# A change to a kernel

A Trainium2 kernel in raw Bass. Each change is traced through the code before it is run; then its result is given, and at the end why.

## The inputs

From the reference program:

~~~python
D_MODEL = 1024
BATCH = 1
SEQ = 512
DEPTH = 2
DEC_BATCH = 8
DEC_SEQ = 1
PAST_LEN = 2048
PAGE_SIZE = 128
N_A = DEPTH // 2
N_B = DEPTH - N_A
RWKV_HEAD = 64
RWKV_H = D_MODEL // RWKV_HEAD
DECAY_LORA = 64
AAA_LORA = 64
N_MIX = 6
GN_EPS = 64e-5
MLA_H = 8
QK_NOPE = 128
QK_ROPE = 64
V_HEAD = 128
Q_LORA = 384
KV_LORA = 256
ROPE_THETA = 10000.0
ATTN_SCALE = (QK_NOPE + QK_ROPE) ** -0.5
Q_BLOCK = 128
EPS = 1e-6
kernel_name = "yoco_rwkv7_mla_step"
_drawn_inputs = setup_inputs
def setup_inputs(seed: int = 0) -> dict:
    key = jax.random.key(seed)
    ks = iter(jax.random.split(key, 64))
    def nrm(shape, scale=1.0):
        return jax.random.normal(next(ks), shape, jnp.float32) * scale
    D = D_MODEL
    n_pages = PAST_LEN // PAGE_SIZE
    n_used = DEC_BATCH * n_pages
    n_phys = n_used + n_used // 4
    page_table = jax.random.permutation(next(ks), n_phys)[:n_used].reshape(DEC_BATCH, n_pages).astype(jnp.int32)
    H, K = RWKV_H, RWKV_HEAD
    return {
        "x_prompt": nrm((BATCH, SEQ, D)),
        "x_sample": nrm((DEC_BATCH, DEC_SEQ, D)),
        "c_prompt": nrm((BATCH, D)),
        "c_sample": nrm((DEC_BATCH, D)),
        "state_wkv": nrm((N_A, DEC_BATCH, H, K, K), 0.3),
        "state_shift": nrm((N_A, DEC_BATCH, D)),
        "cache_kv_latent": nrm((n_phys, PAGE_SIZE, KV_LORA)),
        "cache_k_rope": nrm((n_phys, PAGE_SIZE, QK_ROPE)),
        "page_table": page_table,
        "ada_w": nrm((DEPTH, D, 3 * D), 0.5 * D ** -0.5),
        "ada_b": nrm((DEPTH, 3 * D), 0.02),
        "norm_pre": 1.0 + nrm((DEPTH, D), 0.02),
        "norm_post": 1.0 + nrm((DEPTH, D), 0.02),
        "a_mu": jax.random.uniform(next(ks), (N_A, N_MIX, D), jnp.float32),
        "a_w_in": nrm((N_A, 4, D, D), D ** -0.5),
        "a_w0": -2.0 + nrm((N_A, D), 0.5),
        "a_w1": nrm((N_A, D, DECAY_LORA), D ** -0.5),
        "a_w2": nrm((N_A, DECAY_LORA, D), 0.5 * DECAY_LORA ** -0.5),
        "a_a0": nrm((N_A, D), 0.3),
        "a_a1": nrm((N_A, D, AAA_LORA), D ** -0.5),
        "a_a2": nrm((N_A, AAA_LORA, D), 0.5 * AAA_LORA ** -0.5),
        "a_k_k": 0.85 + nrm((N_A, D), 0.02),
        "a_k_a": 1.0 + nrm((N_A, D), 0.02),
        "a_r_k": nrm((N_A, H, K), 0.1),
        "a_gn_w": 1.0 + nrm((N_A, D), 0.02),
        "a_gn_b": nrm((N_A, D), 0.02),
        "a_w_out": nrm((N_A, D, D), D ** -0.5),
        "kv_ada_w": nrm((D, 2 * D), 0.5 * D ** -0.5),
        "kv_ada_b": nrm((2 * D,), 0.02),
        "kv_norm": 1.0 + nrm((D,), 0.02),
        "kv_w_a": nrm((D, KV_LORA + QK_ROPE), D ** -0.5),
        "kv_a_norm": 1.0 + nrm((KV_LORA,), 0.02),
        "kv_w_b": nrm((KV_LORA, MLA_H, QK_NOPE + V_HEAD), KV_LORA ** -0.5),
        "b_w_in": nrm((N_B, D, Q_LORA + MLA_H * V_HEAD), D ** -0.5),
        "b_q_norm": 1.0 + nrm((N_B, Q_LORA), 0.02),
        "b_w_q": nrm((N_B, Q_LORA, MLA_H, QK_NOPE + QK_ROPE), Q_LORA ** -0.5),
        "b_w_out": nrm((N_B, MLA_H * V_HEAD, D), (MLA_H * V_HEAD) ** -0.5),
    }
def setup_inputs(seed=0):
    import zlib
    import numpy as np
    out = dict(_drawn_inputs(seed))
    spreads = {}
    factors = {'norm_post': 4.63, 'a_gn_w': 6.062, 'a_gn_b': 6.429, 'kv_norm': 3.155, 'b_q_norm': 6.515}
    for name, (base, spread) in spreads.items():
        noise = np.random.default_rng([zlib.crc32(name.encode()), seed]).standard_normal(out[name].shape)
        drawn = base * np.exp(spread * noise) if base else spread * noise
        out[name] = __import__('jax').numpy.asarray(drawn.astype(out[name].dtype))
    for name, factor in factors.items():
        out[name] = (out[name] * factor).astype(out[name].dtype)
    return out
~~~

## The kernel

This version passes the check below. Parts that the changes do not touch are left out, as marked.

~~~python
from contextlib import ExitStack
import numpy as np
import concourse.bass as bass
from concourse import mybir
F32 = mybir.dt.float32
I32 = mybir.dt.int32
ALU = mybir.AluOpType
ACT = mybir.ActivationFunctionType
AX_X = mybir.AxisListType.X
P = 128
D = 1024
KT = D // P
T = 512
NS = 8
N = T + NS
HALF = N // 2
HD = 64
PAIRS = D // P
# ... lines 19 to 40 left out
(V_PRE0, V_PRE1, V_POST0, V_POST1, V_MU, V_W0, V_A0, V_KK, V_KA, V_RK, V_GNW, V_GNB, V_KVN) = (
    0, 1, 2, 3, 4, 10, 11, 12, 13, 14, 15, 16, 17)
NVEC = 18
ADA_COLS = 512
ADA_GROUPS = 8 * D // ADA_COLS
ADA_MT = ADA_COLS // P
MOD_TILES = 8 * KT
M_SH0, M_SC0, M_G0, M_SH1, M_SC1, M_G1, M_SHK, M_SCK = (KT * i for i in range(8))
E05 = float(np.exp(np.float32(-0.5)))
ADA_FIRST = 4
ADA_PAIRS = PAIRS
# ... lines 52 to 54 left out
def build(nc, d, o):
    ctx = ExitStack()
    with ctx:
        def sb(name, shape, dt=F32):
            return ctx.enter_context(nc.sbuf_tensor(name, shape, dt))
        def sem(name):
            return ctx.enter_context(nc.semaphore(name))
        ring = sb("ring", [P, 3, 4096])
        R0 = sb("R0", [P, KT, N])
        R1 = sb("R1", [P, KT, N])
        R2 = sb("R2", [P, KT, N])
        XM = sb("XM", [P, 4, KT, N])
        vecs = sb("vecs", [P, NVEC, KT])
        ident = sb("ident", [P, P])
        ones = sb("ones", [P, P])
        cT = sb("cT", [P, KT, 1 + NS])
        adab = sb("adab", [P, MOD_TILES])
        mod = sb("mod", [P, MOD_TILES, 1 + NS])
        A0 = sb("A0", [P, KT, 1 + NS])
        decbuf = sb("decbuf", [P, 8, PAIRS, NS])
# ... lines 75 to 84 left out
        cutX = cutter(ring[:, 2, :], 4096)
        cut0 = cutter(R0[:, :, :].rearrange("p a b -> p (a b)"), KT * N)
        cut2 = cutter(R2[:, :, :].rearrange("p a b -> p (a b)"), KT * N)
# ... lines 88 to 110 left out
        wa = cut0(2 * N).rearrange("p (a n) -> p a n", a=2)
        sg, aT = wa[:, 0, :], wa[:, 1, :]
        cum, cumx = cut2(N), sg
        ecum, einv = cut0(N), cut2(N)
        kkT, sqk = cut2(N), cut2(N)
        tmb = sqk
# ... lines 117 to 122 stand in the diff
        shin = ring[:, 2, KT * P:KT * P + KT * NS].rearrange("p (k n) -> p k n", k=KT)
        shout = ring[:, 2, 1200:1200 + KT * (1 + NS)].rearrange("p (k n) -> p k n", k=KT)
        pj = ctx.enter_context(nc.psum_tensor("pj", [P, 2, 2, 512], F32))
        bk = ctx.enter_context(nc.psum_tensor("bk", [P, 4, 512], F32))
        pjs = [pj[:, s, :, 0:HALF] for s in range(2)]
        def two(ap):
            return ap.rearrange("p (a n) -> p a n", a=2)
        Sd = XM[:, 0, :, :].rearrange("p k n -> p (k n)")[:, 0:HD * HD].rearrange("p (i j) -> p i j", i=HD)
        Wd1 = XM[:, 1, :, :].rearrange("p k n -> p (k n)")[:, 0:HD * HD].rearrange("p (i j) -> p i j", i=HD)
        Wd2 = XM[:, 2, :, :].rearrange("p k n -> p (k n)")[:, 0:HD * HD].rearrange("p (i j) -> p i j", i=HD)
        Y = XM[:, 3, :, :]
        GATE = XM[:, 3, :, :]
        HN = XM[:, 1, :, :]
        HK = XM[:, 2, :, :]
        H1 = XM[:, 0, :, :]
        SQ = R2[:, :, :]
        QN = XM[:, 2, :, :]
        R2g = R2[:, :, :].rearrange("p a b -> p (a b)")
        QP = R2g[:, 0:4 * N].rearrange("p (i n) -> p i n", i=4)
        UV = R2g[:, 4 * N:4 * N + 2048].rearrange("p (a e) -> p a e", a=2)
        KN = XM[:, 1, :, :].rearrange("p k n -> p (k n)")[:, 0:H * T].rearrange("p (h t) -> p h t", h=H)
        VN = XM[:, 0, :, :].rearrange("p k n -> p (k n)")[:, 0:TT * D].rearrange("p (t e) -> p t e", t=TT)
# ... lines 145 to 181 left out
        R1g = R1[:, :, :].rearrange("p a b -> p (a b)")
        CKg = [R1g[:, 0:4096], ring[:, 0, :], ring[:, 1, :]]
        CRg = [ring[:, 2, i * 1024:(i + 1) * 1024] for i in range(3)]
# ... lines 185 to 187 left out
        KC = [x.rearrange("p (a k) -> p a k", a=2) for x in (ring[:, 2, 3072:4096], qag[:, 0:1024])]
        KR = [decbuf[:, :, :, :].rearrange("p a b c -> p (a b c)")[0:ROPE], qag[0:ROPE, 1024:1536]]
        WO = [ring[:, 1, :], R1g[:, 0:4096]]
        ptab = sb("ptab", [P, NS], I32)
        pidx = sb("pidx", [P, NS], I32)
        prow = sb("prow", [P, 1])
        s_const = sem("constants_loaded")
        s_mask = sem("masks_loaded")
# ... lines 196 to 201 stand in the diff
        s_sq = sem("squares_ready")
        s_ss = sem("square_sums_done")
        s_ms = sem("mean_squares_ready")
        s_rstd = sem("rstd_ready")
        s_xm = sem("mixed_input_ready")
        s_l1 = sem("lora1_loaded")
        s_hid = sem("lora_hidden_products")
        s_hida = sem("lora_hidden_by_act")
        s_hidr = sem("lora_hidden_ready")
        s_shout = sem("shift_rows_ready")
# ... lines 212 to 310 left out
        LATE = ADA_FIRST + ADA_PAIRS
        stream = [("ada", LATE), ("w_out", 0), ("w_out", 1), ("ada", LATE + 1), ("ada", LATE + 2), ("ada", LATE + 3), ("kv_w_a", 0),
                  ("b_w_in", 0), ("b_w_in", 1), ("b_w_in", 2), ("w_q", 0), ("w_q", 1), ("uk", 0)]
        SI = {key: n for n, key in enumerate(stream)}
# ... lines 315 to 322 left out
        def used(n):
            name, g = stream[n]
            if name == "ada":
# ... lines 326 to 331 left out
            def mark(ins, s=None):
                s = own if s is None else s
                count[id(s)] = count.get(id(s), 0) + 1
                ins.then_inc(s, 1)
                return s, count[id(s)]
            def then(ins, s=None):
                eng.wait_ge(*mark(ins, s))
            return then, mark
        def store_state(sp, m):
            sp.wait_ge(s_Soa, m + 1)
            for h in range(2):
# ... lines 343 to 353 stand in the diff
            def pair_weights(m):
                sp.dma_start(ring[:, m % 2, :], d["w_in"][m]).then_inc(s_pw[m % 2], 16)
                sp.dma_start(lora2[:, m % 2, :], d["lora2"][m]).then_inc(s_pw[m % 2], 16)
            def ada_group(j):
                sp.dma_start(ring[:, j % 2, :], d["ada"][ADA_FIRST + j]).then_inc(s_adl[j % 2], 16)
            def load(n):
                name, g = stream[n]
                src = d[name][g]
                sp.dma_start(ring[:, n % 3, 0:src.shape[1]], src).then_inc(s_w[n % 3], 16)
            for m in range(2):
                sp.wait_ge(s_ada_mm, ADA_FIRST - 1 + m)
                pair_weights(m)
            for m in range(PAIRS):
                if m == PAIRS - 1:
                    load(0)
                sp.wait_ge(s_pjm, NUSE * m + U_G + 1)
                ada_group(m)
                if m == PAIRS - 1:
                    sp.dma_start(Sd, d["Sd"]).then_inc(s_sd, 16)
                sp.wait_ge(s_ada_mm, ADA_FIRST + m + 1)
                if m + 2 < PAIRS:
                    pair_weights(m + 2)
                if m == PAIRS - 1:
                    load(1)
                store_state(sp, m)
            sp.wait_ge(s_yT, PAIRS)
            sp.wait_ge(s_pp, 3 * PAIRS)
            sp.wait_ge(s_pa, 4 * PAIRS)
            load(2)
            sp.dma_start(R0[:, :, :], d["xT"]).then_inc(s_xr, 16)
            for name, dst in (("cosT", cosT), ("sinT", sinT), ("cosN", cosN), ("sinN", sinN), ("kvg", kvg),
                              ("qng", qng), ("causal", causal)):
                sp.dma_start(dst, d[name]).then_inc(s_cb, 16)
            sp.wait_ge(s_dd, 4)
            sp.dma_start(o["wkv_s"], Sd).then_inc(s_dso, 16)
            for n in range(3, len(stream)):
                sp.wait_ge(*used(n - 3))
                load(n)
            sp.wait_ge(s_kvn, 5)
            for n in range(NS):
                if n >= 1:
                    sp.wait_ge(s_dv, n)
                sp.dma_start(ckr[0:1, :], kvn[n:n + 1, TT, 0:KVL]).then_inc(s_ckr, 16)
                if n >= NS - 2:
                    i = n - (NS - 2)
                    sp.dma_start(WO[i], d["b_w_out"][i]).then_inc(s_bw[i], 16)
            for k in range(0, KT, 2):
                sp.wait_ge(s_res, KT + k + 2)
                sp.dma_start(o["y"][:, k:k + 2, :], R0[:, k:k + 2, :]).then_inc(s_y, 16)
            sp.wait_ge(s_y, 16 * KT // 2)
            sp.wait_ge(s_Sst, 32 * PAIRS)
            sp.wait_ge(s_store, 16)
            sp.wait_ge(s_dso, 16)
            sp.wait_ge(s_kvo, 160)
        @block.scalar
        def _(act):
            then, mark = counter(act, s_act)
            A = nc.scalar.activation
            nc.scalar.preload_act_table_set("natural_log_exp_and_others")
            for name, dst in (("scanm", scanm), ("maskM", maskM), ("lowm", lowm), ("lv1", lv1), ("lvm", lvm),
                              ("id64", id64), ("bones", bones)):
                act.dma_start(dst, d[name]).then_inc(s_mask, 16)
            act.dma_start(lora1, d["lora1"]).then_inc(s_l1, 16)
# ... lines 417 to 427 stand in the diff
            then(A(two(lhid)[0:LORA], pjs[0][0:LORA], ACT.Exp, scale=2.0))
            then(A(lhid[0:LORA], lhid[0:LORA], ACT.Ln, bias=1.0))
            mark(A(lhid[0:LORA], lhid[0:LORA], ACT.Exp, scale=-1.0), s_hida)
            act.wait_ge(s_hid, 2)
            mark(A(two(lhid)[LORA:P], pjs[1][LORA:P], ACT.Identity), s_hida)
            def prep(m, part):
                v = m % 2
                if part == "r":
                    act.wait_ge(s_pjm, NUSE * m + U_R + 1)
                    if m >= 1:
                        act.wait_ge(s_pd, 5 * m)
                        act.wait_ge(s_pp, 3 * m)
                    if m >= 2:
                        act.wait_ge(s_yT, m - 1)
                    mark(A(two(rT), pjs[0], ACT.Identity), s_ra)
                if part == "k":
                    act.wait_ge(s_pjm, NUSE * m + U_K + 1)
                    mark(A(two(kT), pjs[1], ACT.Identity))
                    mark(A(two(sqk), pjs[1], ACT.Square, scale=vecs[:, V_KK, m:m + 1]), s_ra)
                if part == "v":
                    act.wait_ge(s_pjm, NUSE * m + U_V + 1)
                    mark(A(two(vT), pjs[0], ACT.Identity), s_ra)
                if part == "g":
                    act.wait_ge(s_pjm, NUSE * m + U_G + 1)
                    then(A(two(gT[v]), pjs[1], ACT.Exp, scale=-1.0))
                    then(A(gT[v], gT[v], ACT.Ln, bias=1.0))
                    mark(A(gT[v], gT[v], ACT.Exp, scale=-1.0), s_pa)
                if part == "wa":
# ... lines 456 to 458 left out
                    mark(A(two(sg), pjs[0], ACT.Exp, scale=-1.0, bias=nw0[:, m:m + 1]), s_ra)
                    act.wait_ge(s_pjm, NUSE * m + U_A + 1)
                    then(A(two(aT), pjs[1], ACT.Exp, scale=-1.0, bias=na0[:, m:m + 1]), s_ra)
                    then(A(wa, wa, ACT.Ln, bias=1.0))
                    mark(A(wa, wa, ACT.Exp, scale=-1.0), s_pa)
                if part == "kk":
                    act.wait_ge(s_rd, 3 * m + 1)
                    then(A(sqk, sqk, ACT.Ln))
                    mark(A(sqk, sqk, ACT.Exp, scale=-0.5), s_pa)
                if part == "cum":
                    act.wait_ge(s_pd, 5 * m + 1)
                    mark(A(ecum, cum, ACT.Exp, scale=-E05))
                    mark(A(einv, cum, ACT.Exp, scale=E05))
                    mark(A(cumx, cumx, ACT.Exp, scale=-E05), s_pa)
                if part == "tv":
                    act.wait_ge(s_pjm, NUSE * m + U_TV + 1)
                    act.wait_ge(s_zero, 1)
                    mark(A(Vx[v].rearrange("p c (h x) -> p c h x", x=HD)[:, :, 0:3:2, :],
                           pj[:, 0, 0, :].rearrange("p (c h x) -> p c h x", c=TT, h=2), ACT.Identity), s_ra)
                if part == "tb":
                    act.wait_ge(s_pjm, NUSE * m + U_TB + 1)
                    mark(A(BK[v].rearrange("p a c j -> p a (c j)"), pj[:, 1, :, :], ACT.Identity), s_ra)
            def scan(m, ch):
# ... lines 482 to 486 left out
                mark(A(rhs[pr], bk[pr, 3, 0:P], ACT.Copy, scale=-1.0), s_sce)
                act.wait_ge(s_sc, n + 2)
                mark(A(SAx[pr].rearrange("p (h x) -> p h x", x=HD)[:, 0:3:2, :],
                       bk[pr, 0, 0:P].rearrange("p (h x) -> p h x", h=2), ACT.Identity), s_sce)
            def norm(m):
                act.wait_ge(s_sc, 4 * NCH * (m + 1))
                mark(A(yc, bk[:, 2, :], ACT.Identity), s_gna)
                act.wait_ge(s_ada_mm, ADA_FIRST + m + 1)
                mark(A(adarow, pj[0:9, 0, 1, :], ACT.Identity), s_adr)
                act.wait_ge(s_So, m + 1)
                mark(A(Sout, bk[:, 3, 0:P], ACT.Identity), s_Soa)
# ... lines 498 to 500 left out
                then(A(ysq, bk[:, 1, :], ACT.Ln, scale=1.0 / HD, bias=GN_EPS))
                mark(A(ysq, ysq, ACT.Exp, scale=-0.5), s_gna)
            for part in ("r", "k", "wa", "v", "kk", "cum", "g", "tv", "tb"):
                prep(0, part)
            for m in range(PAIRS):
                more = m + 1 < PAIRS
                if more:
                    for part in ("r", "k", "wa", "v"):
                        prep(m + 1, part)
                for ch in range(NCH):
                    scan(m, ch)
                    if more and ch == 1:
                        prep(m + 1, "kk")
                    if more and ch == 2:
                        prep(m + 1, "cum")
                    if more and ch == 3:
                        prep(m + 1, "g")
                    if more and ch == 6:
                        prep(m + 1, "tv")
                norm(m)
                if more:
                    prep(m + 1, "tb")
            act.wait_ge(s_yT, PAIRS)
            act.wait_ge(s_pp, 3 * PAIRS)
            act.wait_ge(s_Sst, 32 * PAIRS)
            def ada_rows(i):
                act.wait_ge(s_wu, i + 1)
                mark(A(laterow, bk[0:9, 0, :], ACT.Identity), s_lr)
            def ada_tiles(i):
                act.wait_ge(s_lt, i + 1)
                for t in range(ADA_MT):
                    n = ADA_MT * (LATE + i) + t
                    mark(A(mod[:, n, :], bk[:, 1, 9 * t:9 * t + 9], ACT.Identity, bias=adab[:, n:n + 1]), s_adb)
            act.wait_ge(s_dt, 1)
            mark(A(dturn[0:HD, 0:4, :], pj[0:HD, 0, 0, :].rearrange("p (q j) -> p q j", q=4), ACT.Identity))
            then(A(dturn[0:HD, 4:6, :], pj[0:HD, 0, 1, 0:256].rearrange("p (q j) -> p q j", q=2), ACT.Identity), s_dta)
# ... lines 537 to 590 left out
            for k in range(KT):
                mark(A(H1[:, k, 0:T], HN[:, k, 0:T], ACT.Identity, scale=A0[:, k, 0:1], bias=mod[:, M_SH1 + k, 0:1]), s_hha)
            for t in range(5):
# ... lines 594 to 598 left out
                mark(A(kss[0:n, 1:2], kss[0:n, 1:2], ACT.Exp, scale=-0.5), s_kvr)
                act.wait_ge(s_kvt, t + 1)
                mark(A(ckvT[:, :, t * P:t * P + n], bk[:, 2, 0:2 * n].rearrange("p (a n) -> p a n", a=2), ACT.Identity))
                mark(A(kpeT[:, t * P:t * P + n], bk[:, 2, 2 * n:3 * n], ACT.Identity), s_kvs)
# ... lines 603 to 605 left out
            for t in range(QT + KT):
                act.wait_ge(s_bm, t + 1)
                if t < QT:
                    mark(A(two(SQ[:, t, :]), pjs[t % 2], ACT.Square), s_nq)
                    mark(A(two(qa[:, t, :]), pjs[t % 2], ACT.Identity), s_ba)
                else:
                    g = GATE[:, t - QT, :]
                    then(A(two(g), pjs[t % 2], ACT.Exp, scale=-1.0))
                    then(A(g, g, ACT.Ln, bias=1.0))
                    mark(A(g, g, ACT.Exp, scale=-1.0), s_ba)
# ... lines 616 to 618 left out
            for t in range(H):
                act.wait_ge(s_bm, B_Q + t + 1)
                mark(A(two(QN[:, t, :]), pjs[(B_Q + t) % 2], ACT.Identity), s_ba)
# ... lines 622 to 625 left out
            for t in range(H):
                act.wait_ge(s_bm, base + t + 1)
                mark(A(KN[:, t, :], bk[:, t % 2, :], ACT.Identity), s_ba)
            for t in range(2 * TT):
                act.wait_ge(s_bm, base + H + t + 1)
                mark(A(VN[:, t // 2, (t % 2) * 512:(t % 2) * 512 + 512], bk[:, t % 2, :], ACT.Identity), s_ba)
            act.wait_ge(s_bm, base + H + 2 * TT + 1)
            mark(A(qlat, bk[:, 2, 0:2 * H * NS].rearrange("p (a h s) -> p a h s", a=2, h=H), ACT.Identity), s_ba)
            def row_exp(n):
# ... lines 635 to 637 left out
                mark(A(PN[:, 0:w], bk[:, 0, 0:w], ACT.Exp, scale=SCALE, bias=nmx[:, 0:1], accum_out=den[:, 0:1]), s_sa1)
            def rows_turned(n):
# ... lines 640 to 642 left out
                mark(A(PTb[:, 0:n % TT + 1, :], bk[:, 1, 0:w].rearrange("p (b q) -> p b q", q=P), ACT.Identity), s_pa1)
            def cache_turned(n):
# ... lines 645 to 647 left out
                mark(A(KC[n % 2], pj[:, 0, :, :], ACT.Identity), s_kta)
            def decode_exp(s):
                act.wait_ge(s_dsd, s + 1)
                mark(A(drow, drow, ACT.Exp, scale=SCALE, bias=dnm, accum_out=dden), s_dsa)
            def weights_turned(s):
                act.wait_ge(s_dpt, s + 1)
                act.wait_ge(s_dv, s)
                mark(A(prT[:, 0:NPAGES, :], bk[:, 3, 0:P].rearrange("p (g h) -> p g h", h=H), ACT.Identity))
                mark(A(prT[0:1, NPAGES, :], bk[0:1, 3, P:P + H], ACT.Identity), s_dpa)
# ... lines 657 to 673 left out
            out_tile(1, SPL)
            out_rows_turned(1)
            for t in range(SPL + 1, KT):
                out_tile(1, t)
            rstd(st)
        @block.tensor
# ... lines 680 to 695 stand in the diff
                        for a in range(2):
# ... lines 697 to 702 stand in the diff
                for k in range(KT):
                    for a in range(2):
                        last = mm(pj[e * LORA:(e + 1) * LORA, e, a, 0:HALF], lora1[:, k, e * LORA:(e + 1) * LORA],
                                  XM[:, e, k, a * HALF:(a + 1) * HALF], start=(k == 0), stop=(k == KT - 1))
                last.then_inc(s_hid, 1)
            def project(m, e, k0=0, k1=KT):
# ... lines 709 to 715 stand in the diff
                            pe.wait_ge(s_ada_out, ADA_FIRST + m - 1)
                        if m >= 1:
                            pe.wait_ge(s_ra, 7 * m - 1)
                        else:
                            pe.wait_ge(s_hida, 2)
                    if e == 1 and m >= 1:
# ... lines 722 to 726 left out
                w = ring[:, m % 2, :].rearrange("p (e k c) -> p e k c", e=4, k=KT)
                for k in range(k0, k1):
                    for a in range(2):
                        last = mm(pj[:, s, a, 0:HALF], w[:, e, k, :], XM[:, e, k, a * HALF:(a + 1) * HALF],
# ... lines 731 to 753 left out
            def turn_v(m):
                pe.wait_ge(s_rd, 3 * m + 1)
                for t in range(TT):
                    last = tr(pj[:, 0, 0, t * P:(t + 1) * P], vT[:, t * P:(t + 1) * P], ident[:, :])
                last.then_inc(s_pjm, 1)
            def turn_bk(m):
                pe.wait_ge(s_pd, 5 * m + 5)
                pe.wait_ge(s_rd, 3 * m + 3)
                for a, x in ((0, cum), (1, sqk)):
                    for t in range(TT):
                        last = tr(pj[:, 1, a, t * P:(t + 1) * P], x[:, t * P:(t + 1) * P], ident[:, :])
                last.then_inc(s_pjm, 1)
            def chunk_products(m, half):
# ... lines 767 to 774 left out
                for h in range(2):
                    r = slice(h * HD, (h + 1) * HD)
                    for u in range(4):
                        t, cp = 2 * half + u // 2, u % 2
                        ch = 2 * t + cp
                        for a, x in ((0, Bt), (1, Kt_)):
# ... lines 781 to 784 left out
            def plain_products(m):
                v = m % 2
                pe.wait_ge(s_Me, 5 * m + 4)
                for h in range(2):
                    r = slice(h * HD, (h + 1) * HD)
                    for ch in range(NCH):
                        t, cp = ch // 2, ch % 2
                        last = mm(bk[cp * C:(cp + 1) * C, h, t * C:(t + 1) * C], AR[v][r, ch, 0, :],
                                  Bt[r, ch * C:(ch + 1) * C], start=True, stop=True)
# ... lines 794 to 808 left out
            def ada_slice(m, k):
                if k == 0:
                    pe.wait_ge(s_adl[m % 2], 16 * (m // 2 + 1))
                    pe.wait_ge(s_rd, 3 * m + 4 if m + 1 < PAIRS else 3 * m + 3)
                    pe.wait_ge(s_ada_out, ADA_FIRST + m)
                w = ring[:, m % 2, :].rearrange("p (k e) -> p k e", k=KT)
                last = mm(pj[0:9, 0, 1, :], cT[:, k, :], w[:, k, :], start=(k == 0), stop=(k == KT - 1))
                if k == KT - 1:
                    last.then_inc(s_ada_mm, 1)
            def fill(m, ch, gap):
                if ch < 3 and m + 1 < PAIRS:
                    k = 2 + 2 * ch + gap
                    project(m + 1, 3, k, k + 1)
# ... lines 822 to 828 stand in the diff
            def scan(m, ch):
                v = m % 2
                t, cp = ch // 2, ch % 2
                pr = slice(cp * C, (cp + 1) * C)
                n = NCH * m + ch
# ... lines 834 to 859 left out
            def norm(m):
# ... lines 861 to 864 left out
                tr(bk[:, 3, 0:P], SS[0], ident[:, :]).then_inc(s_So, 1)
                if m + 1 < PAIRS:
# ... lines 867 to 881 left out
            for m in range(PAIRS):
                more = m + 1 < PAIRS
                chunk_products(m, 0)
                plain_products(m)
                if more:
                    project(m + 1, 0)
                for l in range(NLEV):
                    level_z(m, l)
                    if more:
# ... lines 891 to 902 left out
                for ch in range(NCH):
                    scan(m, ch)
                    if more and ch == 0:
                        head_sums(m + 1, 0)
                    if more and ch == 4:
                        turn_v(m + 1)
                    if more and ch == 5:
                        head_sums(m + 1, 1)
                norm(m)
                if more:
# ... lines 913 to 915 left out
            pe.wait_ge(s_yT, PAIRS)
            pe.wait_ge(s_Soa, PAIRS)
            pe.wait_ge(s_pp, 3 * PAIRS)
# ... lines 919 to 922 left out
            def ada(i):
                n = SI[("ada", LATE + i)]
                arrived(n)
                pe.wait_ge(s_lr, i)
                w = ring[:, n % 3, :].rearrange("p (k e) -> p k e", k=KT)
                for k in range(KT):
                    last = mm(bk[0:9, 0, :], cT[:, k, :], w[:, k, :], start=(k == 0), stop=(k == KT - 1))
                last.then_inc(s_wu, 1)
            def ada_turn(i):
                pe.wait_ge(s_lr, i + 1)
                pe.wait_ge(s_adb, ADA_MT * i)
# ... lines 934 to 989 left out
            tr(pj[:, 1, 1, 0:HD], ydt[0:HD, :], ident[0:HD, 0:HD]).then_inc(s_ydt, 1)
# ... lines 991 to 1151 left out
            def turn_weights(s):
                pe.wait_ge(s_dsa, s + 1)
                pe.wait_ge(s_dvd, s)
                for g in range(NPAGES):
                    tr(bk[:, 3, g * H:(g + 1) * H], drow[:, g * P:(g + 1) * P], ident[0:H, 0:H])
                tr(bk[0:1, 3, P:P + H], drow[:, PAST:PAST + 1], ident[0:H, 0:H]).then_inc(s_dpt, 1)
# ... lines 1158 to 1165 left out
            def turn_values(s):
# ... lines 1167 to 1169 left out
                for a in range(2):
                    last = tr(bk[:, 3, a * H:(a + 1) * H], dval[:, a * P:(a + 1) * P], ident[0:H, 0:H])
# ... lines 1172 to 1216 left out
        def _(pool):
            then, mark = counter(pool, s_pool)
            G = nc.gpsimd
            pool.wait_ge(s_const, 80)
            then(G.tensor_scalar(nw0, vecs[:, V_W0, :], -1.0, None, ALU.mult), s_zp)
            then(G.tensor_scalar(na0, vecs[:, V_A0, :], -1.0, None, ALU.mult), s_zp)
            then(G.tensor_scalar(omka, vecs[:, V_KA, :], -1.0, 1.0, ALU.mult, ALU.add), s_zp)
# ... lines 1224 to 1229 stand in the diff
                pool.wait_ge(s_pa, 4 * m + 1)
                if m >= 1:
                    pool.wait_ge(s_pd, 5 * m)
                    pool.wait_ge(s_rd, 3 * m)
                then(G.tensor_scalar(kmT, aT, col(V_KA), omka[:, m:m + 1], ALU.mult, ALU.add))
                pool.wait_ge(s_ra, 7 * m + 2)
                then(G.tensor_tensor(kmT, kmT, kT, ALU.mult), s_pp)
                pool.wait_ge(s_pd, 5 * m + 2)
                then(G.tensor_tensor(bT, kkT, aT, ALU.mult), s_pp)
                pool.wait_ge(s_pa, 4 * m + 4)
                pool.wait_ge(s_rd, 3 * m + 3)
                for q, x in enumerate((rT, kmT, vT, kkT, bT, ecum, bon[v], gT[v])):
                    last = G.tensor_copy(decbuf[:, q, m, :], x[:, T:N])
# ... lines 1243 to 1245 left out
            bi = lambda q: dq[:, q, :].unsqueeze(1).to_broadcast([P, HD, HD])
            bj = lambda x: x.unsqueeze(2).to_broadcast([P, HD, HD])
            pool.wait_ge(s_dq, 32)
            mark(G.tensor_tensor(Wd2, bj(dq[:, 2, :]), bi(1), ALU.mult), s_dp)
            pool.wait_ge(s_dd, 1)
            mark(G.tensor_tensor(Sd, Sd, bi(5), ALU.mult), s_dp)
            pool.wait_ge(s_pidx, 1)
            pool.wait_ge(s_bm, B_L + 1)
            def gather(s_):
                off = bass.IndirectOffsetOnAxis(ap=pidx[:, s_:s_ + 1], axis=0)
                G.indirect_dma_start(CKg[s_ % 3], None, d["cache_c"], off).then_inc(s_ck[s_ % 3], 16)
                G.indirect_dma_start(CRg[s_ % 3], None, d["cache_r"], off).then_inc(s_ck[s_ % 3], 16)
            for s_ in range(NS):
                if s_ >= 3:
                    pool.wait_ge(s_dv, s_ - 2)
                gather(s_)
        @block.vector
        def _(dve):
            then, mark = counter(dve, s_dve)
# ... lines 1265 to 1301 stand in the diff
                    if k < KT - 1:
                        mark(last)
                then(last, s_xm)
            dve.wait_ge(s_hida, 1)
            then(V.tensor_scalar(lhid[0:LORA], lhid[0:LORA], -2.0, 1.0, ALU.mult, ALU.add), s_hidr)
            def chunk(x, t0=0):
                return x[:, 0:T].rearrange("p (c t) -> p c t", c=NCH)
            def prep(m, part):
                v = m % 2
                col = lambda n: vecs[:, n, m:m + 1]
                if part == "g":
                    dve.wait_ge(s_pa, 4 * m + 4)
                    if m >= 1:
                        dve.wait_ge(s_pp, 3 * m)
                        dve.wait_ge(s_pjm, NUSE * m)
                    then(V.tensor_tensor(two(gT[v]), pjs[1], two(gT[v]), ALU.mult), s_rd)
                if part == "cum":
                    dve.wait_ge(s_pa, 4 * m + 1)
                    dve.wait_ge(s_mask, 112)
                    then(V.tensor_tensor_scan(cum, scanm, sg, 0.0, ALU.mult, ALU.add))
                    then(V.tensor_tensor(cumx, cum, sg, ALU.subtract), s_pd)
                if part == "ss":
                    dve.wait_ge(s_pjm, NUSE * m + U_SS + 1)
                    then(V.tensor_scalar(two(sqk), pjs[0], 1e-24, None, ALU.max), s_rd)
                if part == "kk":
                    dve.wait_ge(s_pa, 4 * m + 2)
                    then(V.scalar_tensor_tensor(kkT, kT, col(V_KK), sqk, ALU.mult, ALU.mult), s_pd)
                if part == "rk":
                    dve.wait_ge(s_pp, 3 * m + 1)
                    then(V.scalar_tensor_tensor(tmb, rT, col(V_RK), kmT, ALU.mult, ALU.mult), s_pd)
                if part == "bon":
                    dve.wait_ge(s_pjm, NUSE * m + U_BO + 1)
                    then(V.tensor_tensor(two(bon[v]), pjs[1], two(vT), ALU.mult), s_rd)
                if part == "ar":
                    dve.wait_ge(s_pa, 4 * m + 3)
                    then(V.tensor_tensor(AR[v][:, :, 0, :], chunk(kkT), chunk(cumx), ALU.mult))
                    then(V.tensor_tensor(AR[v][:, :, 1, :], chunk(rT), chunk(ecum), ALU.mult))
                    then(V.tensor_copy(pc[:, v, :], ecum[:, C - 1:T:C]))
                if part == "bt":
                    dve.wait_ge(s_pp, 3 * m + 2)
                    then(V.tensor_tensor(Bt, bT[:, 0:T], einv[:, 0:T], ALU.mult))
                    then(V.tensor_tensor(Kt_, kmT[:, 0:T], einv[:, 0:T], ALU.mult), s_pd)
                if part == "bh":
                    pcb = pc[:, v, :].unsqueeze(2).to_broadcast([P, NCH, C])
                    then(V.tensor_tensor(chunk(cum), chunk(Bt), pcb, ALU.mult))
                    then(V.tensor_tensor(chunk(sqk), chunk(Kt_), pcb, ALU.mult), s_pd)
            def masks(m):
                if m == 0:
                    dve.wait_ge(s_store, 16)
                for i, n in enumerate((2, 3, 0, 1)):
# ... lines 1352 to 1354 left out
                    then(V.tensor_tensor(MM[:, b0:b0 + 2, :, :].rearrange("p b q t -> p b (q t)"),
                                         bk[:, n, :].rearrange("p (b x) -> p b x", b=2),
                                         maskM.unsqueeze(1).to_broadcast([P, 2, 256]), ALU.mult), s_Me)
                dve.wait_ge(s_M, 5 * m + 5)
                then(V.tensor_tensor(Mab.rearrange("p (h b) t -> p h b t", h=2),
                                     bk[:, 0:2, 0:256].rearrange("p h (b t) -> p h b t", b=TT),
                                     lowm.unsqueeze(1).unsqueeze(1).to_broadcast([P, 2, TT, C]), ALU.mult), s_Me)
                idb = id64.unsqueeze(1).to_broadcast([P, BLK, C])
                for x, dst, a in ((MM[:, :, 0, :], Tt, 1), (Mab, Tm, 0)):
                    then(V.scalar_tensor_tensor(dst, x, -1.0, lv1[:, a, :].unsqueeze(1).to_broadcast([P, BLK, C]),
                                                ALU.mult, ALU.mult))
                    then(V.tensor_tensor(dst, dst, idb, ALU.add), s_Te if a else None)
            def level_z(m, l):
                dve.wait_ge(s_Z, NLEV * m + l + 1)
                then(V.tensor_tensor(Zt, bk[:, 0, :].rearrange("p (b t) -> p b t", b=BLK),
                                     lvm[:, l, :].unsqueeze(1).to_broadcast([P, BLK, C]), ALU.mult), s_Ze)
            def level_t(m, l):
                n = (2 * NLEV - 1) * m + 2 * l
                dve.wait_ge(s_T, n + 1)
                mark(V.tensor_tensor(Tt, Tt, bk[:, 2, :].rearrange("p (b t) -> p b t", b=BLK), ALU.subtract), s_Te)
                if l < NLEV - 1:
                    dve.wait_ge(s_T, n + 2)
                    mark(V.tensor_tensor(Tm, Tm, bk[:, 1, :].rearrange("p (b t) -> p b t", b=BLK), ALU.subtract))
            def scan(m, ch):
# ... lines 1379 to 1381 left out
                for h in range(2):
                    r = slice(h * HD, (h + 1) * HD)
                    last = V.scalar_tensor_tensor(SS[(ch + 1) % 2][r, r], SS[ch % 2][r, r], pc[r, v, ch:ch + 1],
                                                  bk[r, 1, r], ALU.mult, ALU.add)
                    if h == 0:
                        mark(last)
# ... lines 1388 to 1394 stand in the diff
                                     ALU.add), s_ada_out)
            def norm(m):
# ... lines 1397 to 1402 stand in the diff
                then(V.tensor_scalar(yc, yc, vecs[:, V_GNW, m:m + 1], vecs[:, V_GNB, m:m + 1], ALU.mult, ALU.add))
                then(V.tensor_tensor(yc, yc, bon[v][:, 0:T], ALU.add))
                then(V.tensor_tensor(R1[:, m, 0:T], yc, gT[v][:, 0:T], ALU.mult), s_yT)
            then(V.memset(SS[1], 0.0))
            for part in ("cum", "ss", "kk", "rk", "g", "ar", "bon", "bt", "bh"):
                prep(0, part)
            for m in range(PAIRS):
                more = m + 1 < PAIRS
# ... lines 1411 to 1415 left out
                    level_z(m, l)
                    level_t(m, l)
                if more:
                    prep(m + 1, "cum")
                for ch in range(NCH):
# ... lines 1421 to 1428 stand in the diff
            dve.wait_ge(s_pt, 32)
            then(V.tensor_scalar(pidx[:, :], ptab[:, :], 8.0, prow[:, 0:1], ALU.mult, ALU.add), s_pidx)
            dve.wait_ge(s_dq, 32)
            dve.wait_ge(s_sd, 16)
            then(V.tensor_tensor(Wd1, Sd, bi(3), ALU.mult), s_dd)
            then(V.tensor_reduce(sa, Wd1, AX_X, ALU.add))
            then(V.tensor_tensor(Wd1, bj(sa), bi(4), ALU.mult), s_dd)
            dve.wait_ge(s_dp, 1)
            then(V.tensor_tensor(Wd2, Wd2, Wd1, ALU.subtract), s_dd)
            dve.wait_ge(s_dp, 2)
            then(V.tensor_tensor(Sd, Sd, Wd2, ALU.add), s_dd)
            then(V.tensor_tensor(Wd1, Sd, bi(0), ALU.mult))
            then(V.tensor_reduce(yd, Wd1, AX_X, ALU.add))
# ... lines 1442 to 1444 left out
            then(V.tensor_scalar(yd, yd, bag[:, 0:1], rsd, ALU.subtract, ALU.mult), s_dd)
            dve.wait_ge(s_ydt, 1)
            r1d = R1[:, :, T:N]
            bc = lambda x: x.unsqueeze(2).to_broadcast([P, KT, NS])
            then(V.tensor_tensor(r1d, pj[:, 1, 1, 0:HD].rearrange("p (m s) -> p m s", m=PAIRS), bc(vecs[:, V_GNW, :]), ALU.mult))
            then(V.tensor_tensor(r1d, r1d, bc(vecs[:, V_GNB, :]), ALU.add))
            then(V.tensor_tensor(r1d, r1d, decbuf[:, 6, :, :], ALU.add))
            then(V.tensor_tensor(r1d, r1d, decbuf[:, 7, :, :], ALU.mult), s_r1)
            nn = [0]
            def mean(width):
                nn[0] += 1
                dve.wait_ge(s_ns, nn[0])
                mark(V.tensor_scalar(st[:, 0:T], bk[:, 2, :], 1.0 / width, EPS, ALU.mult, ALU.add))
                then(V.tensor_scalar(st[:, T:N], bk[:, 3, 0:NS], 1.0 / width, EPS, ALU.mult, ALU.add), s_nd)
                return nn[0]
            all_k = lambda x: x.unsqueeze(1).to_broadcast([P, KT, N])
            b9 = lambda x: x.unsqueeze(2).to_broadcast([P, KT, 9])
            def residual(layer, gate, post):
                n = mean(D)
                then(V.tensor_tensor(A0[:, :, :], mod[:, gate:gate + KT, :], b9(vecs[:, post, :]), ALU.mult))
                dve.wait_ge(s_na, n)
                dve.wait_ge(s_oa, KT * (layer + 1))
                yd_, sd_ = Y[:, :, T:N], st[:, T:N].unsqueeze(1).to_broadcast([P, KT, NS])
                then(V.tensor_tensor(yd_, yd_, sd_, ALU.mult))
                dve.wait_ge(s_xr, 16)
                then(V.tensor_tensor(yd_, yd_, A0[:, :, 1:9], ALU.mult))
                then(V.tensor_tensor(R0[:, :, T:N], R0[:, :, T:N], yd_, ALU.add))
                for k in range(KT):
                    then(V.tensor_tensor(Y[:, k, 0:T], Y[:, k, 0:T], st[:, 0:T], ALU.mult))
                    mark(V.scalar_tensor_tensor(R0[:, k, 0:T], Y[:, k, 0:T], A0[:, k, 0:1], R0[:, k, 0:T], ALU.mult, ALU.add), s_res)
# ... lines 1475 to 1478 left out
            then(V.tensor_tensor(HN, R0[:, :, :], all_k(st), ALU.mult))
            dve.wait_ge(s_adb, ADA_MT * NADA)
            for a, sc, g in ((A0, M_SC1, V_PRE1), (A1, M_SCK, V_KVN)):
                then(V.tensor_scalar(a[:, :, :], mod[:, sc:sc + KT, :], 1.0, None, ALU.add))
                then(V.tensor_tensor(a[:, :, :], a[:, :, :], b9(vecs[:, g, :]), ALU.mult), s_hh if a is A1 else None)
            for k in range(KT):
                mark(V.tensor_scalar(HK[:, k, 0:T], HN[:, k, 0:T], A1[:, k, 0:1], mod[:, M_SHK + k, 0:1], ALU.mult, ALU.add))
            dve.wait_ge(s_dso, 16)
            for x, a, sh, nm in ((H1, A0, M_SH1, None), (HK, A1, M_SHK, s_hh)):
                then(V.tensor_tensor(x[:, :, T:N], HN[:, :, T:N], a[:, :, 1:9], ALU.mult))
                then(V.tensor_tensor(x[:, :, T:N], x[:, :, T:N], mod[:, sh:sh + KT, 1:9], ALU.add), nm)
            dve.wait_ge(s_cb, 112)
            for t in range(5):
# ... lines 1492 to 1494 left out
                then(V.tensor_scalar(kss[0:c, 1:2], kss[0:c, 0:1], 1.0 / KVL, EPS, ALU.mult, ALU.add), s_kvd)
                mark(V.tensor_tensor(kvn[0:c, t, 256:320], ps[:, 256:320], cosN[0:c, t, :], ALU.mult))
                then(V.tensor_tensor(rt64[0:c], ps[:, 320:384], sinN[0:c, t, :], ALU.mult))
                then(V.tensor_tensor(kvn[0:c, t, 256:320], kvn[0:c, t, 256:320], rt64[0:c], ALU.add))
# ... lines 1499 to 1502 left out
            for t in range(KT):
                dve.wait_ge(s_ba, QT + t + 1)
                then(V.tensor_tensor(two(GATE[:, t, :]), two(GATE[:, t, :]), pjs[(QT + t) % 2], ALU.mult), s_bd)
                if t == 0:
                    dve.wait_ge(s_na, n)
                    then(V.tensor_tensor(qa, qa, st.unsqueeze(1).to_broadcast([P, QT, N]), ALU.mult))
# ... lines 1509 to 1586 left out
def host_layout(i):
# ... lines 1588 to 1602 left out
    ada = np.concatenate([i["ada_w"][0], i["ada_w"][1], i["kv_ada_w"]], 1)
# ... lines 1604 to 1681 left out
~~~

## The check

Each version is built for the chip and then run in the instruction-level simulator with its race detector on. The run must end, and the outputs must be finite and agree with the reference within bounds. A version can fail by a data race, a semaphore race, a deadlock, NaN or inf, wrong values, a read of memory that it has not written, or a refusal by the build. The simulator fills memory that was never written with NaN and refuses most reads of bytes that still belong to an earlier tile.

## Change 1, to the kernel above

~~~diff
--- before.py
+++ after.py
@@ -117,6 +117,7 @@
         gT = [cut2(N) for _ in range(2)]
         bon = [cut2(N) for _ in range(2)]
         Bt, Kt_ = cutA(T), cutA(T)
+        arow = [x[0:9, :] for x in (Bt, Kt_)]
         yc = Zt.rearrange("p b t -> p (b t)")
         ysq = Tm.rearrange("p b t -> p (b t)")
         lora1 = ring[:, 2, 0:KT * P].rearrange("p (k e) -> p k e", k=KT)
@@ -196,6 +197,10 @@
         s_x = sem("x_loaded")
         s_ada = [sem("ada_group_loaded0"), sem("ada_group_loaded1")]
         s_adl = [sem("ada_group_between_pairs0"), sem("ada_group_between_pairs1")]
+        s_a0 = sem("input_scale_ready")
+        s_ha = sem("input_tiles_by_act")
+        s_r2 = sem("shift_difference_ready")
+        s_xmp = sem("mixed_input_by_pool")
         s_adr, s_adt = sem("ada_rows_stored"), sem("ada_rows_turned")
         s_ada_mm = sem("ada_products_done")
         s_ada_out = sem("ada_tiles_stored")
@@ -343,11 +348,12 @@
                 sp.dma_start(o["wkv_p"][2 * m + h], Sout[h * HD:(h + 1) * HD, h * HD:(h + 1) * HD]).then_inc(s_Sst, 16)
         @block.sync
         def _(sp):
-            for name, dst in (("ident", ident[:, :]), ("ones", ones[:, :]), ("vecs", vecs[:, :, :]),
-                              ("adab", adab[:, :]), ("cT", cT[:, :, :])):
+            for name, dst in (("cT", cT[:, :, :]), ("ident", ident[:, :]), ("ones", ones[:, :]),
+                              ("vecs", vecs[:, :, :]), ("adab", adab[:, :])):
                 sp.dma_start(dst, d[name]).then_inc(s_const, 16)
-            sp.dma_start(R0[:, :, :], d["xT"]).then_inc(s_x, 16)
             for g in range(ADA_FIRST):
+                if g == 1:
+                    sp.dma_start(R0[:, :, :], d["xT"]).then_inc(s_x, 16)
                 if g >= 2:
                     sp.wait_ge(s_ada_mm, g - 1)
                 sp.dma_start(ring[:, g % 2, :], d["ada"][g]).then_inc(s_ada[g % 2], 16)
@@ -417,11 +423,24 @@
             act.dma_start(shin, d["shiftT"]).then_inc(s_l1, 16)
             act.dma_start(ptab[:, :], d["page_table"]).then_inc(s_pt, 16)
             act.dma_start(prow[:, :], d["prow"]).then_inc(s_pt, 16)
+            def first_ada_rows(g):
+                act.wait_ge(s_ada_mm, g + 1)
+                if g >= 2:
+                    act.wait_ge(s_adt, g - 1)
+                mark(A(arow[g % 2], bk[0:9, g % 2, :], ACT.Identity), s_adr)
+            first_ada_rows(0)
             act.wait_ge(s_x, 16)
             mark(A(R2[:, :, :], R0[:, :, :], ACT.Square), s_sq)
+            first_ada_rows(1)
             act.wait_ge(s_ms, 1)
             then(A(stat, stat, ACT.Ln))
             mark(A(stat, stat, ACT.Exp, scale=-0.5), s_rstd)
+            first_ada_rows(2)
+            first_ada_rows(3)
+            act.wait_ge(s_a0, 1)
+            for k in range(KT // 2, KT):
+                last = A(R1[:, k, 0:T], R1[:, k, 0:T], ACT.Identity, scale=A0[:, k, 0:1], bias=mod[:, M_SH0 + k, 0:1])
+                mark(last, s_ha)
             act.wait_ge(s_shout, 1)
             act.dma_start(o["shift"], shout).then_inc(s_store, 16)
             act.wait_ge(s_hid, 1)
@@ -680,16 +699,23 @@
         def _(pe):
             mm, tr = nc.tensor.matmul, nc.tensor.transpose
             pe.wait_ge(s_const, 80)
+            def first_ada_turn(g):
+                pe.wait_ge(s_adr, g + 1)
+                if g >= 2:
+                    pe.wait_ge(s_ada_out, g - 1)
+                for t in range(ADA_MT):
+                    last = tr(bk[:, 2 + g % 2, 9 * t:9 * t + 9], arow[g % 2][:, t * P:(t + 1) * P], ident[0:9, 0:9])
+                last.then_inc(s_adt, 1)
             for g in range(ADA_FIRST):
                 pe.wait_ge(s_ada[g % 2], 16 * (g // 2 + 1))
                 if g >= 2:
-                    pe.wait_ge(s_ada_out, g - 1)
+                    pe.wait_ge(s_adr, g - 1)
                 w = ring[:, g % 2, :].rearrange("p (k e) -> p k e", k=KT)
-                for t in range(ADA_MT):
-                    for k in range(KT):
-                        last = mm(bk[:, g % 2, 9 * t:9 * t + 9], w[:, k, t * P:(t + 1) * P], cT[:, k, :],
-                                  start=(k == 0), stop=(k == KT - 1))
+                for k in range(KT):
+                    last = mm(bk[0:9, g % 2, :], cT[:, k, :], w[:, k, :], start=(k == 0), stop=(k == KT - 1))
                 last.then_inc(s_ada_mm, 1)
+                if g >= 1:
+                    first_ada_turn(g - 1)
                 if g == 1:
                     pe.wait_ge(s_sq, 1)
                     for k in range(KT):
@@ -697,6 +723,7 @@
                             last = mm(pj[:, 0, a, 0:HALF], ones[:, :], R2[:, k, a * HALF:(a + 1) * HALF],
                                       start=(k == 0), stop=(k == KT - 1))
                     last.then_inc(s_ss, 1)
+            first_ada_turn(ADA_FIRST - 1)
             pe.wait_ge(s_l1, 32)
             for e in range(2):
                 pe.wait_ge(s_xm, e + 1)
@@ -709,7 +736,10 @@
                 s = e % 2
                 if k0 == 0:
                     if m == 0:
-                        pe.wait_ge(s_xm, (5, 6, 3, 4)[e])
+                        if e == 3:
+                            pe.wait_ge(s_xmp, 1)
+                        else:
+                            pe.wait_ge(s_xm, (4, 5, 3)[e])
                     if e == 0:
                         pe.wait_ge(s_pw[m % 2], 32 * (m // 2 + 1))
                         if m >= 2:
@@ -822,7 +852,7 @@
                 if ch >= 4:
                     ada_slice(m, 2 * (ch - 4) + gap)
             def ada_turn(m):
-                pe.wait_ge(s_adr, m + 1)
+                pe.wait_ge(s_adr, ADA_FIRST + m + 1)
                 for t in range(ADA_MT):
                     last = tr(pj[:, 0, 1, 9 * t:9 * t + 9], adarow[:, t * P:(t + 1) * P], ident[0:9, 0:9])
                 last.then_inc(s_adt, 1)
@@ -1224,6 +1254,13 @@
             then(G.memset(SAx[:, HD:2 * HD], 0.0), s_zero)
             then(G.memset(Vx[0][:, :, HD:2 * HD], 0.0), s_zero)
             then(G.memset(Vx[1][:, :, HD:2 * HD], 0.0), s_zero)
+            pool.wait_ge(s_r2, 1)
+            for k in range(KT):
+                last = G.scalar_tensor_tensor(XM[:, 3, k, :], R2[:, k, :], vecs[:, V_MU + 3, k:k + 1], R1[:, k, :],
+                                              ALU.mult, ALU.add)
+                if k < KT - 1:
+                    mark(last)
+            then(last, s_xmp)
             for m in range(PAIRS):
                 v = m % 2
                 col = lambda n: vecs[:, n, m:m + 1]
@@ -1265,37 +1302,37 @@
             V = nc.vector
             dve.wait_ge(s_const, 80)
             def ada(g):
-                dve.wait_ge(s_ada_mm, g + 1)
+                dve.wait_ge(s_adt, g + 1)
                 mark(V.tensor_tensor(mod[:, ADA_MT * g:ADA_MT * (g + 1), :],
-                                     bk[:, g % 2, 0:36].rearrange("p (t n) -> p t n", n=9),
+                                     bk[:, 2 + g % 2, 0:36].rearrange("p (t n) -> p t n", n=9),
                                      adab[:, ADA_MT * g:ADA_MT * (g + 1)].unsqueeze(2).to_broadcast([P, ADA_MT, 9]),
                                      ALU.add), s_ada_out)
             ada(0)
-            ada(1)
             dve.wait_ge(s_ss, 1)
             then(V.tensor_scalar(two(stat), pjs[0], 1.0 / D, EPS, ALU.mult, ALU.add), s_ms)
             dve.wait_ge(s_rstd, 1)
             dve.wait_ge(s_x, 16)
             then(V.tensor_tensor(R1[:, :, :], R0[:, :, :], stat.unsqueeze(1).to_broadcast([P, KT, N]), ALU.mult))
-            for g in range(2, ADA_FIRST):
+            for g in range(1, ADA_FIRST):
                 ada(g)
             dve.wait_ge(s_ada_out, ADA_FIRST)
             then(V.tensor_scalar(A0[:, :, :], mod[:, M_SC0:M_SC0 + KT, :], 1.0, None, ALU.add))
             then(V.tensor_tensor(A0[:, :, :], A0[:, :, :],
-                                 vecs[:, V_PRE0, :].unsqueeze(2).to_broadcast([P, KT, 9]), ALU.mult))
-            for k in range(KT):
+                                 vecs[:, V_PRE0, :].unsqueeze(2).to_broadcast([P, KT, 9]), ALU.mult), s_a0)
+            for k in range(KT // 2):
                 mark(V.tensor_scalar(R1[:, k, 0:T], R1[:, k, 0:T], A0[:, k, 0:1], mod[:, M_SH0 + k, 0:1],
                                      ALU.mult, ALU.add))
             then(V.tensor_tensor(R1[:, :, T:N], R1[:, :, T:N], A0[:, :, 1:9], ALU.mult))
             then(V.tensor_tensor(R1[:, :, T:N], R1[:, :, T:N], mod[:, M_SH0:M_SH0 + KT, 1:9], ALU.add))
-            then(V.tensor_copy(shout, R1[:, :, T - 1:N]), s_shout)
+            dve.wait_ge(s_ha, KT // 2)
             mark(V.tensor_tensor(R2[:, :, 1:T], R1[:, :, 0:T - 1], R1[:, :, 1:T], ALU.subtract))
             mark(V.tensor_scalar(R2[:, :, 0:1], R1[:, :, 0:1], -1.0, None, ALU.mult))
             dve.wait_ge(s_l1, 32)
-            then(V.tensor_tensor(R2[:, :, T:N], shin, R1[:, :, T:N], ALU.subtract))
-            for n, (e, dst) in enumerate(((4, 0), (5, 1), (2, 2), (3, 3), (0, 0), (1, 1))):
-                if n >= 4:
-                    dve.wait_ge(s_hid, n - 3)
+            then(V.tensor_tensor(R2[:, :, T:N], shin, R1[:, :, T:N], ALU.subtract), s_r2)
+            then(V.tensor_copy(shout, R1[:, :, T - 1:N]), s_shout)
+            for n, (e, dst) in enumerate(((4, 0), (5, 1), (2, 2), (0, 0), (1, 1))):
+                if n >= 3:
+                    dve.wait_ge(s_hid, n - 2)
                 for k in range(KT):
                     last = V.scalar_tensor_tensor(XM[:, dst, k, :], R2[:, k, :], vecs[:, V_MU + e, k:k + 1],
                                                   R1[:, k, :], ALU.mult, ALU.add)
@@ -1388,7 +1425,7 @@
                 then(last, s_Se)
             def ada_between(j):
                 g = ADA_FIRST + j
-                dve.wait_ge(s_adt, j + 1)
+                dve.wait_ge(s_adt, ADA_FIRST + j + 1)
                 mark(V.tensor_tensor(mod[:, ADA_MT * g:ADA_MT * (g + 1), :],
                                      pj[:, 0, 1, 0:36].rearrange("p (t n) -> p t n", n=9),
                                      adab[:, ADA_MT * g:ADA_MT * (g + 1)].unsqueeze(2).to_broadcast([P, ADA_MT, 9]),
@@ -1397,6 +1434,8 @@
                 v = m % 2
                 dve.wait_ge(s_gnp, 2 * m + 1)
                 then(V.scalar_tensor_tensor(yc, bk[:, 0, :], -1.0 / HD, yc, ALU.mult, ALU.add), s_gnd)
+                if m + 1 < PAIRS:
+                    prep(m + 1, "bh")
                 ada_between(m)
                 dve.wait_ge(s_gna, 3 * m + 3)
                 then(V.tensor_tensor(yc, yc, ysq, ALU.mult))
@@ -1421,8 +1460,6 @@
                     scan(m, ch)
                     if more and 1 <= ch <= 7:
                         prep(m + 1, (None, "ss", "kk", "rk", "g", "ar", "bon", "bt")[ch])
-                if more:
-                    prep(m + 1, "bh")
                 norm(m)
             bi = lambda q: dq[:, q, :].unsqueeze(1).to_broadcast([P, HD, HD])
             bj = lambda x: x.unsqueeze(2).to_broadcast([P, HD, HD])
~~~

### Trace

1. The hunks in order.
- `arow`: two [9, 512] views of `Bt` and `Kt_`.
- New semaphores `s_a0`, `s_ha`, `s_r2`, `s_xmp`.
- SP: `cT` loads first; the `xT` load into R0 moves behind ada group 0.
- ACT: `first_ada_rows` copies bk banks 0/1 to `arow`; ACT scales R1 tiles 4..7.
- PE: the ada products become `bk[0:9, g % 2, :]`, and turns go into bk banks 2/3.
- PE `project`: new `s_xm` thresholds, and `s_xmp` for e=3.
- `ada_turn` and `ada_between` counts are shifted by ADA_FIRST.
- Pool: eight `scalar_tensor_tensor` write XM[:, 3] from R2 and R1.
- DVE: `ada` reads banks 2/3; R1 is split with ACT; `shout` is copied later; five mixes instead of six.
- DVE `norm`: `prep(m + 1, "bh")` moves inside.

2. SP loads. Five constants still give 80 on `s_const`. R0 loads once, `s_x` 16. Ring slot 0 is refilled for g=2 after `s_ada_mm` 1, and slot 1 for g=3 after 2. Pair weights wait for `s_ada_mm` 3 and 4. Each wait covers the last reader of the slot. Closed.

3. Can the ada start-up deadlock?
- PE g=0: products in bank 0, `s_ada_mm` 1. ACT rows(0): `s_adr` 1.
- PE g=1: bank 1, `s_ada_mm` 2; turn(0) needs `s_adr` 1, writes bank 2, `s_adt` 1; then `s_sq` 1, which ACT gives after rows(0) and R0; `s_ss` 1.
- ACT rows(1) needs `s_ada_mm` 2, then `s_ms`. DVE passes `ada(0)` with `s_adt` 1, then `s_ss`, and gives `s_ms`.
- PE g=2: `s_adr` 1, bank 0, `s_ada_mm` 3; turn(1) needs `s_adr` 2, bank 3, `s_adt` 2.
- PE g=3: `s_adr` 2, bank 1; turn(2) needs `s_adr` 3 and `s_ada_out` 1; turn(3) needs `s_adr` 4 and `s_ada_out` 2.
- ACT rows(2) needs `s_adt` 1, and rows(3) needs `s_adt` 2.
Every wait has an earlier producer. There is no cycle.

4. Banks and `arow`. PE rewrites bank 0 at g=2 after ACT read it (`s_adr` 1), and bank 2 at turn(2) after DVE read it (`s_ada_out` 1). `arow[0]` is rewritten after `s_adt` 1. The output is 512 fp32, one bank, which the Trainium skill's PSUM page gives as the limit. All 36 turned columns per group are read as written. `cutA` is defined in left-out lines, so aliases of `Bt` are not judged here. The first later `Bt` write comes in DVE `prep(0, "bt")`, after `s_adt` 4.

5. Later counts. `s_adr` starts the pairs at 4, and `ada_turn(m)` waits for 4+m+1. `s_adt` is also 4, and `ada_between(j)` waits for 4+j+1. Both agree.

6. R1 split. DVE marks tiles 0..3; ACT does k = 4..7 after `s_a0` 1. `s_a0` follows the R1 product, A0 and all of `mod` 0..15. ACT marks `s_ha` inside the loop, four times, and DVE waits for `KT // 2` = 4. The columns T:N written meanwhile by DVE are disjoint from 0:T. DVE waits on its own counter before R2 is formed, which covers tiles 0..3. Closed.

7. `shout`. It is copied after R1 is final, and ACT waits for `s_shout` 1 before the DMA. Its ring[2] columns 1200..1271 lie outside `shin` (1024..1087). Closed.

8. Mix thresholds. The DVE order is now (4,0), (5,1), (2,2), (0,0), (1,1). `s_xm` 1 and 2 feed the lora, 3 is v, 4 is r, 5 is k. PE's `(4, 5, 3)[e]` matches. The wait `s_hid` n-2 gives 1 for n=3 and 2 for n=4, so XM 0 and 1 are free before their rewrite. Closed.

9. Pool mix, inputs. Pool waits for `s_r2` 1, on the last R2 writer. The two R2 writes before it are marked on DVE's own counter, ahead on a strict FIFO queue. XM[:, 3] has no earlier user in the printed start-up. PE waits for `s_xmp` 1 at e=3; the last increment follows seven marked Pool instructions. All operands are SBUF, and PSUM is not touched. Whether `scalar_tensor_tensor` is accepted on GpSimd: the Trainium skill does not say.

10. Pool mix, end of the R2 read. Who overwrites R2 next, and does that writer wait for Pool? R2 is not kept: `cut2 = cutter(R2...)`, `cum, cumx = cut2(N), sg`, `ecum, einv = cut0(N), cut2(N)`, `kkT, sqk = cut2(N), cut2(N)`. Pool reads every column of `R2[:, k, :]` for k = 0..7, so each cut2 tile overlaps its reads. Before the change all R2 reads of the mixes were DVE's, so PE's `s_xm` waits covered them.

The first printed writer in pair 0 is ACT `prep(0, "k")`:
`act.wait_ge(s_pjm, NUSE * m + U_K + 1)`, then `mark(A(two(sqk), pjs[1], ACT.Square, ...), s_ra)`.
That wait leads to PE's r and k projections. They need `s_xm` 4 and 5, `s_pw`, and `s_hida` 2. None comes from Pool after its mix.

11. Could another edge order it? Signals that Pool gives after its reads are its own counter, `s_xmp`, `s_pp`, and much later `s_dp` and `s_ck`. The first `s_pp` needs `s_pa` 1, which ACT gives in "wa", after `sqk`. So only `s_xmp` remains, awaited solely in `project(0, 3)`.

Could that projection precede k? Both g and k use `pjs[1]` (e % 2 = 1). ACT's fixed order is "r", "k", "wa", "v", "kk", "cum", "g", and it reads k from `pjs[1]` before g. If g were projected first, k would replace it before ACT read g. So k comes first, and PE has not yet waited on `s_xmp` when it lets ACT write `sqk`. The left-out lines of the old code cannot name `s_xmp`, a new semaphore.

12. The same hole in DVE: `prep(0, "cum")` writes `cum`, also in R2, after `s_pa` 1 and `s_mask`. `s_pa` 1 rests on the w and a products and again on nothing from Pool after its mix. Pool's eight passes of 520 columns will usually be over while DVE does forty, so the values probably come out right. Elapsed time is no edge, however. The engines are independent processors ordered only by semaphores, as the Trainium skill's architecture page says, so the read and the write are unordered.

13. Moved `bh`. It now runs after the `s_gnd` product. It writes `cum` and `sqk` from `Bt`, `Kt_` and `pc`, all finished in the scan loop. PE `turn_bk(m+1)` waits for `s_pd` 5(m+1)+5. PE's `norm` is partly left out; ACT's "tb" follows its `norm(m)`. DVE's `bh` depends on `s_gnp` only, so no cycle appears in the printed lines.

14. Weighing. The start-up handshake, the counts and the R1 split hold. The fault is the lifetime of R2: Pool's reads for XM[:, 3] have no ordering against ACT's write of `sqk`, with DVE's write of `cum` next. The missing order holds on every schedule, so the forecast is that the race detector reports it. A build refusal of the Pool instruction is a smaller possibility.

Verdict before the run: it fails with a data race (chance of passing: 10 in 100).

### Result

The version was refused by the build.

~~~text
ValueError: I-8177: Engine Pool is invalid for TensorScalarPtr instruction. Must be DVE. A scalar_tensor_tensor runs only on the Vector engine (DVE), and the compiler refuses the program. Use nc.vector.scalar_tensor_tensor
  line 1711, in kernel: build(nc, d, o)
  line 1246, in build: @block.gpsimd
  line 1259, in _: last = G.scalar_tensor_tensor(XM[:, 3, k, :], R2[:, k, :], vecs[:, V_MU + 3, k:k + 1], R1[:, k, :],
~~~

## Trying a fix

The message refuses `G.scalar_tensor_tensor` in the Pool block: the instruction runs only on DVE. Change 1 moved the g mix there, and step 9 left its acceptance open. The repair needs Pool instructions for R2 * mu + R1. The kernel already gives Pool `tensor_tensor` with broadcast operands (`Wd2`), so a product into `XM[:, 3]`, a wait, and an add of R1 keep the mix on Pool. No other printed Pool line uses the refused form. The build stopped before the race of steps 10 to 12 could show: ACT writes `sqk`, cut from R2, without waiting for Pool. A wait for `s_xmp` 1 before ACT's k writes orders them, and DVE's `cum` too, since `cum` needs `s_pa` 1, which ACT gives later. Waiting there leaves the r and k projections free.

~~~diff
--- before.py
+++ after.py
@@ -462,4 +462,6 @@
                 if part == "k":
                     act.wait_ge(s_pjm, NUSE * m + U_K + 1)
+                    if m == 0:
+                        act.wait_ge(s_xmp, 1)
                     mark(A(two(kT), pjs[1], ACT.Identity))
                     mark(A(two(sqk), pjs[1], ACT.Square, scale=vecs[:, V_KK, m:m + 1]), s_ra)
@@ -1256,10 +1258,7 @@
             then(G.memset(Vx[1][:, :, HD:2 * HD], 0.0), s_zero)
             pool.wait_ge(s_r2, 1)
-            for k in range(KT):
-                last = G.scalar_tensor_tensor(XM[:, 3, k, :], R2[:, k, :], vecs[:, V_MU + 3, k:k + 1], R1[:, k, :],
-                                              ALU.mult, ALU.add)
-                if k < KT - 1:
-                    mark(last)
-            then(last, s_xmp)
+            then(G.tensor_tensor(XM[:, 3, :, :], R2[:, :, :],
+                                 vecs[:, V_MU + 3, :].unsqueeze(2).to_broadcast([P, KT, N]), ALU.mult))
+            then(G.tensor_tensor(XM[:, 3, :, :], XM[:, 3, :, :], R1[:, :, :], ALU.add), s_xmp)
             for m in range(PAIRS):
                 v = m % 2
~~~

Both Pool instructions are of a kind the kernel already builds, and `then` separates the product from the add that reads it. `s_xmp` still rises once. ACT's new wait cannot close a cycle: Pool needs only the constants and `s_r2`, which follows `s_ha`, given earlier by ACT. The remaining risk lies in left-out lines, namely aliases of `Bt` and `Kt_` under `arow`, or another early writer into R2. A pass is likely. Chance of passing: 80 in 100.

The patched version failed with a data race.

~~~text
RaceCondition: Single-core race (core 0)
WRITE(arena) without proper synchronization with prior op READ(arena) which is PE instruction #45, but this WRITE is only synchronized with PE instructions through #36.
Prior Instruction I-1604 :  PE Matmult wait:S[ada_rows_stored]>=2 out=[dt.float32@bk_set+1536:[[2048, 128], [1, 9]]] in=[dt.float32@ident_set:[[128, 9], [1, 9]], dt.float32@arena_set+9016:[[9580, 9], [1, 128]]] start_tensor_calc=True stop_tensor_calc=True is_transpose=True tile_size=(32, 128) tile_position=(0, 0) 
[cut]
~~~

### A second try, on top of the first

The build now accepts both Pool instructions and the first fault is gone; the run shows a fault that the refusal hid. PE #45 is a read: by count, 8 + 8 products, 4 turns, 16 square sums and 8 products precede it, so it is the first transpose of turn(1), reading `arow[1]` at `arena` column 9016 into bank 3. The writer stands in the cut part. PE #36 is the last square sum, which raises `s_ss`. By elimination the writer is likely `stat`, written by DVE after `s_ss` or by ACT after `s_ms`, and likely sharing `Kt_`'s bytes. Change 1's `arow` line put rows there. A wait would not do, since ACT's rows(1) also precedes `s_ms`. Other bytes would serve: XM[:, 0] is first written by a mix, after `s_ada_out` 4.

~~~diff
--- before.py
+++ after.py
@@ -118,5 +118,5 @@
         bon = [cut2(N) for _ in range(2)]
         Bt, Kt_ = cutA(T), cutA(T)
-        arow = [x[0:9, :] for x in (Bt, Kt_)]
+        arow = [XM[0:9, 0, a, 0:T] for a in range(2)]
         yc = Zt.rearrange("p b t -> p (b t)")
         ysq = Tm.rearrange("p b t -> p (b t)")
~~~

XM has its own allocation, so `stat` cannot meet the rows. DVE waits for `s_adt` 4 inside `ada(3)` before its first mix writes XM[:, 0], and that count covers every ACT row copy and PE turn. No size or count changes. What remains is a left-out early use of XM, or a fault later in the run: `shout`, the moved `bh`, or R2's reuse. The first run did not reach those, which keeps some doubt. Chance of passing: 82 in 100.

The patched version passed the check.

The run confirms the three hunks together: Pool keeps the g mix as product and add, ACT waits, and the rows move. The `s_xmp` wait is not proven alone, and nothing was run on a chip. The patch cures the two reported faults; it gives up Pool's overlap with ACT's first k writes. That `stat` shares `Kt_`'s bytes was guessed at left-out lines. ACT's rows(1) precedes ACT's wait for `s_ms`, not `s_ms` itself. If `stat` does share those bytes, one wait before its first write would still not do, because rows(3) could rewrite `arow[1]` before DVE's R1 product has read `stat`.

## Why change 1 failed

The deciding rule comes from the build's message: `scalar_tensor_tensor` belongs to the Vector engine alone, and the build stops at the call that gives it to Pool. Before the change all six mixes were issued as `V.`, so the rule was met.

The first run showed a second fault. Bytes may carry a short-lived buffer only while no other tile on those same bytes is written or still needed. `arow` borrowed the bytes of `Bt` and `Kt_` in the start-up, and another write to those bytes was ordered behind the square sums but not behind PE's turn of group 1. Step 4 looked only at the first later `Bt` write. The old start-up needed no row buffer: PE put the 36 columns straight into PSUM, and DVE read them there. Moving the rows to XM, whose printed writers come after the last turn, ended the report. Which tile was met stands in left-out lines.

R2's reuse was formerly covered by `s_xm` 6 before the k projection. Now `s_xmp` 1 covers Pool's reads; no run tried this without the wait.

On a chip. The build refuses this version, so no program exists and nothing reaches a chip.

The trace in hindsight. Step 9 went wrong. It reached the right line and asked whether `scalar_tensor_tensor` is accepted on GpSimd, then left the question open, and step 14 ranked it below the race. A refusal comes before any simulation, so it had to be weighed first.

The printed code gave a strong hint, though not the rule itself: every other printed `scalar_tensor_tensor` is issued as `V.`, while Pool's printed arithmetic, even `G.tensor_scalar(kmT, aT, col(V_KA), omka[:, m:m + 1], ALU.mult, ALU.add)`, uses `tensor_scalar` and `tensor_tensor`.

Step 4 rightly declined to judge the aliases of `Bt`, but step 14 then counted the start-up handshake as sound. The first run found a race on the bytes of `Kt_`, which `arow` borrows beside `Bt`, so the open question deserved a place in the weighing.

Steps 10 to 12 named the unordered reuse of R2. No run shows it alone.

To carry over. When a change moves an operation from the Vector engine to Pool, check first that the build accepts that instruction form there: `scalar_tensor_tensor` is refused on Pool. When it also borrows another tile's bytes, find every tile on those bytes that is live at that time, not only the next write of the lender.
